# A change to a kernel

A Trainium2 kernel in raw Bass. Each change is traced through the code before it is run; then its result is given, and at the end why.

## The inputs

From the reference program:

~~~python
D_MODEL = 2048
BATCH = 1
SEQ = 512
DEPTH = 1
DEC_BATCH = 8
DEC_SEQ = 1
PAST_LEN = 1024
PAGE_SIZE = 128
N_HEADS = 16
HEAD_DIM = 64
ATTN_WIDTH = N_HEADS * HEAD_DIM
IDX_HEADS = 16
IDX_DIM = 64
TOPK_MAX = 256
POOL_WINDOWS = (2, 4, 8, 16)
POOL_GROUPS = 4
POOL_WIDTH = D_MODEL // 2
POOL_GROUP_WIDTH = POOL_WIDTH // POOL_GROUPS
POOL_STATE_LEN = 15
D_FF = 4 * D_MODEL
Q_BLOCK = 128
EPS = 1e-6
IN_WIDTHS = (ATTN_WIDTH, ATTN_WIDTH, ATTN_WIDTH, IDX_HEADS * IDX_DIM, IDX_DIM, IDX_HEADS, POOL_WIDTH, D_MODEL, D_MODEL)
N_IN = 3 * ATTN_WIDTH + IDX_HEADS * IDX_DIM + IDX_DIM + IDX_HEADS + POOL_WIDTH + 2 * D_MODEL
kernel_name = 'dsa_pool_gated_hybrid'
_drawn_inputs = setup_inputs
def setup_inputs(seed: int = 0) -> dict:
    key = jax.random.key(seed)
    ks = jax.random.split(key, 20)
    f32 = jnp.float32
    n_pages = PAST_LEN // PAGE_SIZE
    n_used = DEC_BATCH * n_pages
    n_pool = n_used + max(1, n_used // 4)
    def nrm(k, shape, scale):
        return jax.random.normal(k, shape, f32) * scale
    page_table = jax.random.permutation(ks[6], n_pool)[:n_used].reshape(DEC_BATCH, n_pages).astype(jnp.int32)
    return {
        'x_prompt': nrm(ks[0], (BATCH, SEQ, D_MODEL), 1.0),
        'x_sample': nrm(ks[1], (DEC_BATCH, DEC_SEQ, D_MODEL), 1.0),
        'cache_k': nrm(ks[2], (DEPTH, n_pool, PAGE_SIZE, N_HEADS, HEAD_DIM), 1.0),
        'cache_v': nrm(ks[3], (DEPTH, n_pool, PAGE_SIZE, N_HEADS, HEAD_DIM), 1.0),
        'cache_kidx': nrm(ks[4], (DEPTH, n_pool, PAGE_SIZE, IDX_DIM), 1.0),
        'state_pool': nrm(ks[5], (DEPTH, DEC_BATCH, POOL_STATE_LEN, POOL_WIDTH), 1.0),
        'page_table': page_table,
        'norm_mix_g': 1.0 + nrm(ks[7], (DEPTH, D_MODEL), 0.1),
        'w_in': nrm(ks[8], (DEPTH, D_MODEL, N_IN), D_MODEL ** -0.5),
        'b_gate': nrm(ks[9], (DEPTH, 2, D_MODEL), 0.1),
        'w_attn_out': nrm(ks[10], (DEPTH, ATTN_WIDTH, D_MODEL), ATTN_WIDTH ** -0.5),
        'w_pool_group': nrm(ks[11], (DEPTH, POOL_GROUPS, POOL_GROUP_WIDTH, POOL_GROUP_WIDTH), POOL_GROUP_WIDTH ** -0.5),
        'pool_scale': 1.0 + nrm(ks[12], (DEPTH, POOL_WIDTH), 0.1),
        'w_pool_out': nrm(ks[13], (DEPTH, POOL_WIDTH, D_MODEL), POOL_WIDTH ** -0.5),
        'w_out': nrm(ks[14], (DEPTH, D_MODEL, D_MODEL), D_MODEL ** -0.5),
        'norm_ffn_g': 1.0 + nrm(ks[15], (DEPTH, D_MODEL), 0.1),
        'w_up': nrm(ks[16], (DEPTH, D_MODEL, D_FF), D_MODEL ** -0.5),
        'w_down': nrm(ks[17], (DEPTH, D_FF, D_MODEL), D_FF ** -0.5),
        'norm_final_g': 1.0 + nrm(ks[18], (D_MODEL,), 0.1),
    }
def setup_inputs(seed=0):
    import zlib
    import numpy as np
    out = dict(_drawn_inputs(seed))
    spreads = {}
    factors = {'b_gate': 2.983}
    for name, (base, spread) in spreads.items():
        noise = np.random.default_rng([zlib.crc32(name.encode()), seed]).standard_normal(out[name].shape)
        drawn = base * np.exp(spread * noise) if base else spread * noise
        out[name] = __import__('jax').numpy.asarray(drawn.astype(out[name].dtype))
    for name, factor in factors.items():
        out[name] = (out[name] * factor).astype(out[name].dtype)
    return out
~~~

## The kernel

This version passes the check below. Parts that the changes do not touch are left out, as marked.

~~~python
from contextlib import ExitStack
import concourse.bass as bass
from concourse import mybir
F32 = mybir.dt.float32
F32R = mybir.dt.float32r
I32 = mybir.dt.int32
U32 = mybir.dt.uint32
ALU = mybir.AluOpType
ACT = mybir.ActivationFunctionType
AX = mybir.AxisListType
P = 128
D = 2048
SEQ = 512
# ... lines 14 to 19 left out
HD = 64
AW = NH * HD
NJ = AW // P
PW = 1024
NSTATE = 15
FF = 4 * D
EPS = 1e-6
KD = D // P
HC = SEQ // 2 + NB // 2
HP = SEQ // 2
# ... lines 30 to 39 left out
N_U = 1
N_QI = N_U + PW // 256
N_GA = N_QI + AW // 256
GA_PAIRS = 4
N_QKV = N_GA + GA_PAIRS
# ... lines 45 to 58 left out
def program(nc, x_prompt, x_sample, cache_k, cache_v, cache_kidx, state_pool, page_table, norm_mix_g, w_in,
# ... lines 60 to 63 left out
    def sem(name):
        return ctx.enter_context(nc.semaphore(name))
    base = (nc.sbuf_base + 31) // 32 * 32
    R1 = 65536
    R2 = R1 + 66560
    R2C = R2 + 33280
    SM = R2 + 66560
    def at(name, shape, dt, off):
        return nc.alloc_sbuf_tensor_at(name, shape, dt, offset=base + off)
# ... lines 73 to 89 left out
    xt = at("xt", [P, 4, D], F32, R2)
    xs = at("xs", [4, 2, D], F32, R2 + 32768)
    mgh = at("mgh", [P, KD, 2, HC], F32R, R2)
    mgl = at("mgl", [P, KD, 2, HC], F32R, R2 + 33280)
    z2h = at("z2h", [P, KD, 2, HC], F32R, R2)
# ... lines 95 to 101 stand in the diff
    BOFF = [0, 128, 384, 768]
    blk_bias = [bias[:, BOFF[i]:BOFF[i] + P * (i + 1)] for i in range(4)]
    ub = at("ub", [P, 3, 528], F32, R2C + 5120)
    wpg = at("wpg", [P, 4, 2, 256], F32, R2C + 11456)
    st = at("st", [NB * NSTATE, PW], F32, R2C + 19648)
    selw = at("selw", [NB * NSTATE, 4, NB], F32, R2C + 23744)
    corr = at("corr", [P, 4, 16], F32, R2C + 23872)
    kiT = at("kiT", [P, SEQ], F32, R2C + 24128)
    wiT = at("wiT", [P, SEQ], F32, R2C + 26176)
    kg = at("kg", [P, 2, 512], F32, R2C + 28224)
    rl = at("rl", [P, 2, SEQ], F32, R2C + 5120)
    kT2 = at("kT2", [P, 2, 512], F32, R2C + 9216)
    rS = at("rS", [P, 512], F32, R2C + 13312)
    w128 = at("w128", [P, NB, NH], F32, R2C + 15360)
    SC = at("SC", [P, 2, NB, 4], F32, R2C + 15872)
# ... lines 117 to 123 stand in the diff
    pr = at("pr", [P, 2, SEQ], F32, R2C + 19456)
    pT = at("pT", [P, 2, SEQ], F32, R2C + 23552)
    on = at("on", [P, 4, P], F32, R2C + 27648)
    kn = at("kn", [P, 4, P], F32, R2C + 29696)
    kv = at("kv", [P, 4, AW], F32, R2C)
    qb = at("qb", [P, 2, AW], F32, R2C + 16384)
    prod = at("prod", [P, AW], F32, R2C + 24576)
    vN = at("vN", [NB, AW], F32, R2C + 28672)
    ident = at("ident", [P, P], F32, SM)
    ones = at("ones", [P, P], F32, SM + 512)
    vecT = at("vecT", [P, 72], F32, SM + 1024)
    gst = at("gst", [P, 2, 2, HC], F32, SM + 1312)
    scS = at("scS", [NB, PAST + 1], F32, SM + 5472)
    gab = at("gab", [P, 2, 2, 2, HC], F32, SM + 1312)
    gax = at("gax", [P, 2, 2, HC], F32, SM + 9632)
    ga = (gab[:, 0], gax)
    gb = gab[:, 1]
    ssum = at("ssum", [P, 2, HC], F32, SM + 9632)
    rvar = at("rvar", [P, 2, HC], F32, SM + 11712)
    Sall = at("Sall", [P, 2, P], F32, SM + 5472)
    pS = at("pS", [P, 257], F32, SM + 6496)
    hmask = at("hmask", [P, NH], F32, SM + 7552)
    bmask = at("bmask", [P, NB], F32, SM + 7616)
# ... lines 147 to 153 stand in the diff
        n = 4
        for s in shape[1:]:
            n *= s
# ... lines 157 to 161 left out
    qS = small("qS", [P, NJ, NB])
    kS = small("kS", [P, NJ, NB])
    vS = small("vS", [P, NJ, NB])
    ws = small("ws", [P, NJ, NB])
    utail = small("utail", [P, NJ, NSTATE])
    qiB = small("qiB", [P, 2, NJ, NB])
# ... lines 168 to 171 left out
    kiNs = small("kiNs", [NB, HD])
# ... lines 173 to 191 left out
    off, top = top, SM + 14170
# ... lines 193 to 199 left out
    idxf = at("idxf", [NB, TOPK_S], F32, R2C + 32256)
    rowf = at("rowf", [NB, TOPK_S], F32, SM + 8576)
    posf = at("posf", [NB, 2, TOPK_S], F32, R2C + 5120)
# ... lines 203 to 208 stand in the diff
    win = w_in[0].rearrange("(k p) n -> p k n", p=P)
    wao = w_attn_out[0].rearrange("(k p) n -> p k n", p=P)
    wpo = w_pool_out[0].rearrange("(k p) n -> p k n", p=P)
# ... lines 212 to 226 left out
    pe_halves = sem("pe_halves")
    drained = [sem("drained0"), sem("drained1")]
# ... lines 229 to 246 left out
    s_kid = sem("indexer_keys_copied_over")
    s_wi = sem("indexer_weights_written")
    s_nt = sem("natural_transposed")
    s_nd = sem("natural_drained")
# ... lines 251 to 258 stand in the diff
    s_kgt = sem("page_keys_transposed")
    s_kgd = sem("page_keys_drained")
    s_isc = sem("indexer_products")
# ... lines 262 to 269 left out
    s_row = sem("rows_computed")
# ... lines 271 to 273 left out
    s_gout = [sem("gates_stored0"), sem("gates_stored1")]
# ... lines 275 to 277 left out
    s_sc = sem("scores_ready")
# ... lines 279 to 339 left out
    class Order:
# ... lines 341 to 345 left out
        def wait(self):
            self.eng.wait_ge(self.s, self.n if self.it is None else self.it * self.per + self.n)
# ... lines 348 to 356 left out
    def wide(u_half):
# ... lines 358 to 365 left out
    STEPS = [(jj, i, hh) for jj in range(2) for i in range(4) for hh in range(2)]
    def qkv_timeline():
        ev = []
        for n, name in enumerate(["q0", "q1", "k0", "k1", "v0", "v1", "g0", "g1"]):
            for s in range(16):
                ev.append((16 * n + s, "unit", (n, s)))
            ev.append((16 * n + 16.5, "drain", (n, name)))
        for x in range(TOP_PER):
            ev.append((16.6 + 16 * (x // 3) + 0.1 * (x % 3), "top", x))
        for jj in range(2):
# ... lines 376 to 399 left out
    def _(sp):
        sp.dma_start(xs[:, :, :], xsm).then_inc(s_x[4], 16)
        sp.dma_start(xt[:, 0, :], xpr[:, 0, :]).then_inc(s_x[0], 16)
        for r, v in ((0, norm_mix_g), (16, norm_ffn_g)):
            sp.dma_start(vec[r:r + 16, :], v[0].rearrange("(k p) -> k p", p=P)).then_inc(s_vec, 16)
        sp.dma_start(vec[32:64, :], b_gate[0].rearrange("g (k p) -> (g k) p", p=P)).then_inc(s_vec, 16)
        sp.dma_start(vec[64:72, :], pool_scale[0].rearrange("(k p) -> k p", p=P)).then_inc(s_vec, 16)
        for t in range(1, 4):
            sp.dma_start(xt[:, t, :], xpr[:, t, :]).then_inc(s_x[t], 16)
        def slot_free(n):
            sp.wait_ge(lo_done, n * 2 - 2)
        def load(n, par, dst, src):
            sp.dma_start(dst, src).then_inc(raw_in[par], 16)
# ... lines 413 to 418 left out
        sp.dma_start(tabI[:, :], page_table).then_inc(s_tab, 16)
        with nc.allow_non_contiguous_dma(reason="64 table entries"):
            for g in range(NPG):
                sp.dma_start(tabG[16 * g:16 * g + 16, :],
                             page_table[:, g:g + 1].rearrange("b g -> g b").to_broadcast([16, NB])).then_inc(s_tabg, 16)
        sp.dma_start(st[:, :], st_in.rearrange("b r c -> (b r) c")).then_inc(s_st, 16)
        sp.wait_ge(s_xT, KD)
        sp.dma_start(wpg[:, :, :, :], w_pool_group[0].rearrange("g (k p) n -> p g k n", p=P)).then_inc(s_wpg, 16)
        sp.dma_start(pool_sample[0, :, 0:NSTATE - 1, :], st_in[:, 1:NSTATE, :]).then_inc(s_sto, 16)
        for m in range(1, 4):
            slot_free(N_U + m)
            load(N_U + m, (N_U + m) % 2, wide_dst((N_U + m) % 2), win[:, :, OFF_U + 256 * m:OFF_U + 256 * m + 256])
        with sp.Fori(0, 2) as it:
            for k in range(2):
                n = it * 2 + (N_QI + k)
                slot_free(n)
                par = (N_QI + k) % 2
                load(n, par, wide_dst(par), win[:, :, bass.ds(it * 512 + (OFF_QI + 256 * k), 256)])
        with sp.Fori(0, GA_PAIRS // 2) as it:
            for k in range(2):
                n = it * 2 + (N_GA + k)
                slot_free(n)
                par = (N_GA + k) % 2
                load(n, par, wide_dst(par), win[:, :, bass.ds(it * 512 + (OFF_G + 256 * (GATES_A + k)), 256)])
        with sp.Fori(0, QKV_IT) as it:
            for k, o in enumerate((OFF_Q, OFF_K, OFF_V, OFF_G + 256 * GATES_Q)):
                n = it * 4 + (N_QKV + k)
                slot_free(n)
                par = (N_QKV + k) % 2
                load(n, par, wide_dst(par), win[:, :, bass.ds(it * 256 + o, 256)])
# ... lines 449 to 454 stand in the diff
            for k in range(2):
                n = it * 2 + (N_C + k)
                slot_free(n)
                par = (N_C + k) % 2
                for f, w in enumerate((wao, wpo)):
                    sp.dma_start(tall_dst(par)[:, :, 256 * f:256 * f + 256],
                                 w[:, :, bass.ds(it * 512 + 256 * k, 256)]).then_inc(raw_in[par], 16)
        with sp.Fori(0, D_PAIRS // 2) as it:
# ... lines 463 to 467 left out
        with sp.Fori(0, E_GROUPS) as it:
# ... lines 469 to 478 left out
        sp.wait_ge(pe_halves, 2 * (2 * N_E + (E_GROUPS - 1) * 2 * E_PAIRS + 2 * UP_PAIRS))
        sp.dma_start(gfin[:, :], norm_final_g.rearrange("(o d) -> o d", o=1).to_broadcast([P, D])).then_inc(s_gf, 16)
        for t in range(5):
            sp.wait_ge(s_yn, t + 1)
            if t < 4:
                sp.dma_start(y_prompt[0, P * t:P * t + P, :], yrow[:, t % 2, :]).then_inc(s_yo[t % 2], 16)
            else:
                sp.dma_start(y_sample[:, 0, :], yrow[0:NB, 0, :]).then_inc(s_yo[0], 16)
        sp.wait_ge(s_yo[0], 48)
        sp.wait_ge(s_yo[1], 32)
        sp.wait_ge(s_sto, 16)
# ... lines 490 to 496 left out
    def _(act):
        def split_high(u, kind="wide", it=None, per=0):
            n = u // 2
            due = landed(n)
            if it is None:
                act.wait_ge(raw_in[n % 2], due)
                if u > 2:
                    act.wait_ge(pe_halves, 2 * (u - 1))
            else:
                act.wait_ge(raw_in[n % 2], it * (landed(n + per // 2) - due) + due)
                act.wait_ge(pe_halves, it * (2 * per) + 2 * (u - 1))
            act.activation(part(hi, kind, u), raw_unit(kind, u), ACT.Copy).then_inc(hi_done, 1)
# ... lines 509 to 515 left out
        for n, (row, q, rows_, arrived) in enumerate(X_ROWS):
            if arrived is not None:
# ... lines 518 to 528 left out
        for a, b, src in PIECES:
            ins = act.activation(part(hi, "wide", 1)[:, :, a:b], rx[:, :, src], ACT.Copy)
        ins.then_inc(hi_done, 2)
        act.wait_ge(s_vecd, 1)
        for m in range(KD):
            act.wait_ge(s_xT, m + 1)
# ... lines 535 to 565 stand in the diff
                act.wait_ge(s_ssc, b - 1)
            act.activation(kT2[:, b % 2, :], AB[:, 2, :], ACT.Copy).then_inc(s_kgd, 1)
        def gate(u, slot, stored, bias_ap, dst, it=None, per=0):
            if it is None:
                act.wait_ge(pe_halves, 2 * (u + 1))
            else:
                act.wait_ge(pe_halves, it * (2 * per) + 2 * (u + 1))
            act.wait_ge(s_gout[slot], stored + 16)
            hold()
            act.activation(gst[:, slot, :, :], PP[:, u % 2, :, 0:HC], ACT.Sigmoid, bias=bias_ap)\
                .then_inc(drained[u % 2], 1)
            if it is None:
                act.wait_ge(drained[u % 2], u // 2 + 1)
            else:
                act.wait_ge(drained[u % 2], it * (per // 2) + (u // 2 + 1))
            act.dma_start(dst, rows(gst[:, slot, :, :])).then_inc(s_gout[slot], 16)
        with act.Fori(0, GA_PAIRS // 2) as it:
            for k in range(4):
                split_high(2 * N_GA + k + 1, "wide", it, 4)
                gate(2 * N_GA + k, k % 2, it * 32 + 16 * (k // 2), vecT[:, bass.ds(it * 4 + (32 + k), 1)],
                     g_dram[it * 4 + k], it, 4)
        with act.Fori(0, QKV_IT) as it:
# ... lines 588 to 593 stand in the diff
                         vecT[:, bass.ds(it * 2 + (32 + 2 * GATES_Q + s), 1)],
                         g_dram[it * 2 + (2 * GATES_Q + s)], it, 8)
                elif kind == "turn":
                    jj, i, hh = STEPS[x]
# ... lines 598 to 600 left out
                elif kind == "knat":
                    act.wait_ge(s_a3d, it * A3_PER + (A3_AT[(kind, x)] + 2))
                    act.dma_start(kout[:, :, bass.ds(it * 256 + P * x, P)], kn[:, :, :]).then_inc(s_ko, 16)
                elif kind == "vnat":
                    act.wait_ge(s_a3d, it * A3_PER + (A3_AT[(kind, x)] + 2))
                    act.dma_start(vout[:, :, bass.ds(it * 256 + P * x, P)], vn[:, x, :, :]).then_inc(s_vo, 16)
        for m in range(2 * GB_PAIRS):
            u = 2 * N_GB + m
            split_high(u + 1, "wide" if m < 2 * GB_PAIRS - 1 else "tall")
            gate(u, m % 2, 16 * (GA_PAIRS + QKV_IT + m // 2), vecT[:, 32 + 2 * GATES_B + m:33 + 2 * GATES_B + m],
                 g_dram[2 * GATES_B + m])
            if m == 8:
                act.wait_ge(s_smx, 1)
                act.activation(pS[:, :], pS[:, :], ACT.Exp, scale=HD ** -0.5, bias=nm[:, 0:1],
                               accum_out=rs[:, 0:1]).then_inc(s_sex, 1)
        act.wait_ge(pe_halves, 4 * N_C)
# ... lines 617 to 622 stand in the diff
            act.dma_start(ga[par].rearrange("p m f c -> p m (f c)"),
                          g_dram[bass.ds(c * 2, 2)].rearrange("m p c -> p m c")).then_inc(s_ga[par], 16)
        def load_gates_b(c):
            act.dma_start(gb.rearrange("p m f c -> p m (f c)"),
                          g_dram[bass.ds(c * 2 + KD, 2)].rearrange("m p c -> p m c")).then_inc(s_gb, 16)
        act.wait_ge(s_gout[0], 16 * (KD + 1))
        act.wait_ge(s_gout[1], 16 * (KD + 1))
# ... lines 630 to 632 left out
        def split_next(k, it):
            if isinstance(it, int):
                u = 4 * it + k + 1
                split_high(2 * N_C + u, "tall" if u < 2 * C_PAIRS else "wide")
            else:
                split_high(2 * N_C + k + 1, "tall", it, 4)
        def merge(it, kk, more):
# ... lines 640 to 642 left out
            for e in range(2):
                act.wait_ge(s_m, it * 4 + (2 * kk + e + 1))
                hold()
                act.activation(mgh[:, it * 4 + (2 * kk + e), :, :], ga[kk][:, e, :, :], ACT.Copy).then_inc(s_mh, 1)
# ... lines 647 to 667 left out
        def residual(k, it, last, end=False):
# ... lines 669 to 674 left out
            act.activation(h[:, it * 4 + k, :, :], AB[:, 0:2, 0:HC], ACT.Copy).then_inc(s_xrd, 1)
            if not last:
                residual_in(it * 4 + (k + 2), k % 2)
            if end:
                act.wait_ge(pe_halves, 4 * N_E)
                for m in range(2):
                    ffn_high(m)
            act.wait_ge(drained[k % 2], it * 2 + (DR_D + k // 2 + 1))
            hold()
            act.activation(sq[:, k % 2, :, :], h[:, it * 4 + k, :, :], ACT.Square).then_inc(s_hsq, 1)
        act.wait_ge(pe_halves, 4 * N_D)
# ... lines 686 to 695 left out
        def group(it, last):
            for c in range(2 * E_PAIRS):
# ... lines 698 to 704 left out
                if c < 2 * UP_PAIRS:
                    act.wait_ge(pe_halves, it * (4 * E_PAIRS) + 2 * (2 * N_E + c + 1))
                    act.activation(gab[:, 0, c % 2, :, :], PP[:, c % 2, :, 0:HC], ACT.Relu)\
                        .then_inc(drained[c % 2], 1)
                    act.wait_ge(s_rq, it * NJ + (c + 1))
                    act.activation(fh[:, c, :, :], gab[:, 1, c % 2, :, :], ACT.Copy).then_inc(s_fh, 1)
# ... lines 711 to 726 left out
    def _(pool):
        def split_low(u, kind="wide", it=None, per=0):
            pool.wait_ge(hi_done, u + 1 if it is None else it * per + (u + 1))
            pool.tensor_tensor(part(lo, kind, u), raw_unit(kind, u), part(hi, kind, u).bitcast(F32), ALU.subtract)\
                .then_inc(lo_done, 1)
# ... lines 732 to 743 left out
        for g in range(4):
            v = selw[:, g, :]
            pool.affine_select(out=v, in_=v, compare_op=ALU.is_ge, fill=0.0, base=(2 << g) - 16,
                               pattern=[[-NSTATE, NB]], channel_multiplier=1).then_inc(p_ord, 1)
            n += 1
            pool.wait_ge(p_ord, n)
            ins = pool.affine_select(out=v, in_=v, compare_op=ALU.is_ge, fill=0.0, base=NSTATE - 1,
                                     pattern=[[NSTATE, NB]], channel_multiplier=-1)
# ... lines 752 to 754 left out
        for a, b, src in PIECES:
            ins = pool.tensor_tensor(part(lo, "wide", 1)[:, :, a:b], rx[:, :, src],
                                     part(hi, "wide", 1)[:, :, a:b].bitcast(F32), ALU.subtract)
        ins.then_inc(lo_done, 2)
        split_low(2)
# ... lines 760 to 762 left out
        pool.wait_ge(p_ord, n)
        def causal(i):
            v = blk_bias[i][:, P * i:P * i + P]
# ... lines 766 to 773 stand in the diff
            pool.indirect_dma_start(out=kg[:, b % 2, :], out_offset=None, in_=kic_rows,
                                    in_offset=bass.IndirectOffsetOnAxis(ap=gidI[:, b:b + 1], axis=0))\
                .then_inc(s_kg[b % 2], 16)
# ... lines 777 to 786 stand in the diff
        for b in range(2, NB):
            gather_ki(b)
        with pool.Fori(0, GA_PAIRS // 2) as it:
            for k in range(4):
                split_low(2 * N_GA + k + 1, "wide", it, 4)
        with pool.Fori(0, QKV_IT) as it:
            for k in range(8):
                split_low(2 * N_QKV + k + 1, "wide", it, 8)
# ... lines 795 to 809 left out
        for m in range(2 * GB_PAIRS):
            if m < 2 * GB_PAIRS - 1:
                split_low(2 * N_GB + m + 1)
# ... lines 813 to 868 left out
    def _(dve):
        order = Order(dve, v_ord)
        then = order.then
        def halves(t):
            return t.rearrange("p (f c) -> p f c", f=2)
# ... lines 874 to 888 left out
        dve.tensor_copy(vecT[:, :], PP[:, 1, 1, 0:72]).then_inc(s_vecd, 1)
        dve.wait_ge(s_vecd, 1)
        for m in range(KD):
            dve.wait_ge(s_zh, m + 1)
            dve.scalar_tensor_tensor(out=zl[:, m, :, :], in0=x_banks(m), scalar=vecT[:, m:m + 1],
                                     in1=zh[:, m, :, :].bitcast(F32), op0=ALU.mult, op1=ALU.subtract)\
# ... lines 895 to 905 left out
        then(dve.tensor_tensor(dlt[:, 1:NPG], tabF[:, 1:NPG], tabF[:, 0:NPG - 1], ALU.subtract))
        then(dve.tensor_scalar(dlt[:, 1:NPG], dlt[:, 1:NPG], -1.0, float(PAGE), ALU.add, ALU.mult))
        for k in range(3):
            order.mark(dve.memset(ub[:, k, 0:16], 0.0))
        order.wait()
# ... lines 911 to 917 stand in the diff
        dve.tensor_scalar(wS[WI, :].rearrange("p (f c) -> p f c", f=2), PP[WI, 1, :, HP:HC], sc, None, ALU.mult)\
            .then_inc(drained[1], 1)
# ... lines 920 to 927 left out
        def group_out(g):
            dve.wait_ge(s_grp, g + 1)
            for e in range(2):
                ins = dve.tensor_scalar(poolT[:, 2 * g + e, :, :], AB[:, 2 * e:2 * e + 2, 0:HC],
                                        vecT[:, 64 + 2 * g + e:65 + 2 * g + e], None, ALU.mult)
            ins.then_inc(s_grpd, 1)
        ki_natural()
        for j in range(NJ):
            u, g = 2 * N_U + j, j // 2
            w = 2 << g
            dve.wait_ge(pe_halves, 2 * (u + 1))
            order.mark(dve.tensor_copy(halves(ub[:, 0, 16:528]), PP[:, u % 2, :, 0:HP]))
            dve.tensor_copy(uS[:, j, :].rearrange("p (f c) -> p f c", f=2), PP[:, u % 2, :, HP:HC])\
                .then_inc(drained[u % 2], 1)
            dve.wait_ge(drained[u % 2], u // 2 + 1)
            order.mark(dve.tensor_copy(utail[:, j, :], ub[:, 0, 528 - NSTATE:528]))
# ... lines 944 to 950 left out
            order.mark(dve.scalar_tensor_tensor(out=poolT[:, j, :, 0:HP], in0=halves(ub[:, cur, 16:528]),
                                                scalar=1.0 / w, in1=halves(ub[:, 0, 16:528]), op0=ALU.mult,
                                                op1=ALU.subtract))
            then(dve.tensor_tensor(ws[:, j, :], ws[:, j, :], uS[:, j, :], ALU.add))
            dve.scalar_tensor_tensor(out=poolT[:, j, :, HP:HC], in0=ws[:, j, :].rearrange("p (f c) -> p f c", f=2),
                                     scalar=1.0 / w, in1=uS[:, j, :].rearrange("p (f c) -> p f c", f=2),
# ... lines 957 to 974 stand in the diff
        for c in range(48):
            i, hd = 1 + c // 16, c % 16
            w = P * (i + 1)
            col = wN[:, i, (hd % 2) * 8 + hd // 2:(hd % 2) * 8 + hd // 2 + 1]
            dve.wait_ge(s_irl, c + 1)
            if hd == 0:
# ... lines 981 to 1008 left out
        for i in range(1, 4):
            dve.wait_ge(s_msk, i + 1)
            with dve.Fori(0, TOPK_P // 8) as it:
                dve.max(m8[:, :], blk_bias[i])
                dve.drain()
                dve.match_replace(blk_bias[i], m8[:, :], blk_bias[i], TAKEN)
                dve.drain()
# ... lines 1016 to 1019 left out
        with dve.Fori(0, QKV_IT) as it:
            order.enter(it, 16)
# ... lines 1022 to 1030 stand in the diff
                    dve.max(m8[0:NB, :], scS[:, :])
                    dve.drain()
                    dve.max_index(i8[:, :], m8[0:NB, :], scS[:, :])
                    dve.drain()
                    dve.match_replace(scS[:, :], m8[0:NB, :], scS[:, :], TAKEN)
                    dve.tensor_copy(idxf[:, bass.ds(it * (8 * TOP_PER) + 8 * x, 8)], i8[:, :])
                    dve.drain()
                elif kind in ("knat", "vnat"):
# ... lines 1039 to 1042 left out
                elif kind == "score":
                    jj, i, hh = STEPS[x]
                    w = P * (i + 1)
                    dve.wait_ge(s_sc, it * 16 + (x + 1))
                    dve.memset(dheld[:, x:x + 1], 0.0)
                    dve.tensor_tensor_reduce(out=pr[:, x % 2, 0:w], in0=AB[:, x % 2, 0:w], in1=blk_bias[i],
                                             scale=-(HD ** -0.5), scalar=3e38, op0=ALU.add, op1=ALU.min,
                                             accum_out=nm[:, x % 2:x % 2 + 1]).then_inc(s_mx, 1)
                elif kind == "turn":
                    jj, i, hh = STEPS[x]
# ... lines 1053 to 1056 left out
                elif kind == "pv":
                    jj, i, hh = STEPS[x]
# ... lines 1059 to 1062 left out
                elif kind == "oT":
                    jj, i, hh = STEPS[x]
# ... lines 1065 to 1079 left out
        ins.then_inc(s_row, 1)
# ... lines 1081 to 1111 left out
        dve.tensor_scalar(nm[:, 0:1], nm[:, 1:2], -(HD ** -0.5), None, ALU.mult).then_inc(s_smx, 1)
# ... lines 1113 to 1124 left out
        dve.tensor_tensor(prod[:, :].rearrange("p (h d) -> p h d", d=HD),
                          AB[:, 2:4, :].rearrange("p f (h d) -> p (f h) d", d=HD),
                          hmask[:, :].unsqueeze(2).to_broadcast([P, NH, HD]), ALU.mult).then_inc(s_so, 1)
# ... lines 1128 to 1132 left out
        for j in range(2 * NJ):
            full, high, low = (attnT, ath, atl) if j < NJ else (poolT, plh, pll)
            dve.wait_ge(s_ch, j + 1)
            dve.tensor_tensor(low[:, j % NJ, :, :], full[:, j % NJ, :, :], high[:, j % NJ, :, :].bitcast(F32),
                              ALU.subtract).then_inc(s_cl, 1)
        with dve.Fori(0, C_PAIRS // 2) as it:
            for kk in range(2):
                for f in range(2):
# ... lines 1141 to 1143 left out
                    for e in range(2):
                        dve.wait_ge(pe_halves, it * 8 + (2 * u + 1 + e))
                        dve.tensor_tensor(g[:, e, :, :], PP[:, e, :, 0:HC], g[:, e, :, :], ALU.mult)\
                            .then_inc(drained[e], 1)
                for e in range(2):
                    dve.wait_ge(drained[e], it * 4 + (N_C + 2 * kk + 2))
# ... lines 1150 to 1156 left out
        dve.wait_ge(pe_halves, 4 * N_D)
        dve.wait_ge(s_ml, KD)
        then(dve.memset(ssum[:, :, :], 0.0))
        def add_product(k, it):
            dve.wait_ge(s_xrd, it * 4 + (k + 2))
            dve.wait_ge(pe_halves, it * 8 + 2 * (2 * N_D + k + 1))
            hm = h[:, it * 4 + k, :, :]
            dve.tensor_tensor(hm, PP[:, k % 2, :, 0:HC], hm, ALU.add).then_inc(drained[k % 2], 1)
# ... lines 1165 to 1176 left out
        for m in range(KD):
            if m == 3:
                add_squares(3, KD // 4 - 1)
            if m == KD - 1:
                dve.wait_ge(drained[1], DR_D + D_PAIRS)
# ... lines 1182 to 1188 left out
        with dve.Fori(0, E_GROUPS) as it:
            order.enter(it, 2 * UP_PAIRS)
            for c in range(2 * UP_PAIRS):
                dve.wait_ge(drained[c % 2], it * (UP_PAIRS + 2 * DN_PAIRS) + (DR_E + c // 2 + 1))
# ... lines 1193 to 1197 left out
                dve.tensor_tensor(fl[:, c, :, :], gab[:, 1, c % 2, :, :], fh[:, c, :, :].bitcast(F32),
                                  ALU.subtract).then_inc(s_fl, 1)
                dve.wait_ge(s_fl, it * NJ + (c + 1))
            for c in range(2 * DN_PAIRS):
                u = 2 * N_E + 2 * UP_PAIRS + c
                for e in range(2):
                    hm = h[:, 2 * c + e, :, :]
                    dve.wait_ge(pe_halves, it * (4 * E_PAIRS) + (2 * u + 1 + e))
                    dve.tensor_tensor(hm, PP[:, e, :, 0:HC], hm, ALU.add).then_inc(drained[e], 1)
            last = UP_PAIRS + 2 * DN_PAIRS
            for e in range(2):
                dve.wait_ge(drained[e], it * last + (DR_E + last))
            order.leave(E_GROUPS)
        dve.tensor_copy(hS[:, :, :].rearrange("p m (f c) -> p m f c", f=2), h[:, :, :, HP:HC]).then_inc(s_hs, 1)
# ... lines 1212 to 1224 left out
    def _(pe):
        def at_(it, a, b):
            return b if it is None else it * a + b
        def unit(u, kind, moving, tiles_before, it=None, per=0, dper=0, hooks=None, ready=None,
                 counts=2):
            pe.wait_ge(lo_done, at_(it, per, u + 1))
            h_w, l_w = part(hi, kind, u), part(lo, kind, u)
            nk, cols = (KD, 1) if kind == "wide" else (8, 2)
            for e in range(cols):
                slot = u % 2 if kind == "wide" else e
                nb = tiles_before[slot] if kind == "wide" else tiles_before[slot]
                if it is not None or nb:
                    pe.wait_ge(drained[slot], at_(it, dper, nb))
                for k in range(nk):
                    if ready:
                        ready(k)
                    mh, ml = moving(k)
                    for n, (w, a) in enumerate(((h_w, mh), (h_w, ml), (l_w, mh))):
                        for f in range(2):
                            mm = pe.matmul(PP[:, slot, f, 0:HC], w[:, k, P * e:P * e + P], a[:, f, :],
                                           start=(k == 0 and n == 0), stop=(k == nk - 1 and n == 2))
                    if k == nk - 1:
# ... lines 1247 to 1252 stand in the diff
            return [(u + 1) // 2, u // 2]
        pe.wait_ge(s_const, 1)
        pe.wait_ge(s_vec, 64)
        pe.transpose(PP[:, 1, 1, 0:72], vec[:, :], ident[0:72, 0:72]).then_inc(s_vecT, 1)
        pe.wait_ge(s_xn, 6)
        def x_turn(m):
# ... lines 1259 to 1264 left out
            for f in range(2):
                mm = pe.transpose(bank[:, f, HP:HC], xs[:, f, c], ident[0:4, 0:4])
# ... lines 1267 to 1269 left out
        unit(1, "wide", z, [0, 0], ready=lambda k: pe.wait_ge(s_zl, k + 1), counts=4,
             hooks={m - 3: (lambda m=m: x_turn(m)) for m in range(3, KD)})
# ... lines 1272 to 1278 left out
        def naturals_ki():
            pe.wait_ge(drained[0], 1)
            pe.wait_ge(drained[1], 1)
            for t in range(4):
                pe.transpose(AB[:, 0, HD * t:HD * t + HD], kiT[0:HD, P * t:P * t + P], ident[0:HD, 0:HD])
                pe.transpose(AB[:, 0, 320 + NH * t:320 + NH * t + NH], wiT[WI, P * t:P * t + P], ident[WI, WI])
            pe.transpose(AB[0:NB, 0, 256:320], kiS[0:HD, :], ident[0:HD, 0:HD])
            pe.transpose(AB[0:NB, 0, 384:400], wS[WI, :], ident[WI, WI]).then_inc(s_nt, 1)
        def pool_group(g):
            pe.wait_ge(s_mix, 2 * g + 2)
            pe.wait_ge(s_wpg, 16)
            if g == 0:
                pe.wait_ge(s_nd, 1)
                pe.wait_ge(s_wsd, 1)
            else:
                pe.wait_ge(s_grpd, g)
            for e in range(2):
                for f in range(2):
                    for k in range(2):
                        mm = pe.matmul(AB[:, 2 * e + f, 0:HC], wpg[:, g, k, P * e:P * e + P],
                                       poolT[:, 2 * g + k, f, :], start=(k == 0), stop=(k == 1))
            mm.then_inc(s_grp, 1)
# ... lines 1301 to 1310 stand in the diff
        for j in range(NJ):
            mm = pe.transpose(AB[0:NB, 2 + j // 4, P * (j % 4):P * (j % 4) + P], uS[:, j, :], ident[:, :])
        mm.then_inc(s_nt, 1)
# ... lines 1314 to 1327 stand in the diff
        pe.wait_ge(s_irl, 48)
        pe.wait_ge(s_qib, 32)
        def turn_ki(b):
# ... lines 1331 to 1337 left out
        for b in range(NB):
# ... lines 1339 to 1341 left out
            for c in range(4):
                for r in range(2):
                    mm = pe.matmul(AB[:, r, 64 * b + 16 * c:64 * b + 16 * c + 16],
                                   kT2[HD * r:HD * r + HD, b % 2, P * c:P * c + P],
                                   qiB[HD * r:HD * r + HD, :, :, b].rearrange("p r j -> p (r j)"), start=True,
# ... lines 1347 to 1352 left out
        pe.matmul(AB[0:NB, 0, 0:P], kiS[0:HD, :], qiB[0:HD, :, :, :].rearrange("p r j b -> p (r j b)"), start=True,
                  stop=True).then_inc(s_sst, 1)
        with pe.Fori(0, GA_PAIRS // 2) as it:
            for k in range(4):
                unit(2 * N_GA + k, "wide", z, before(2 * N_GA + k), it, 4, 2)
        pe.wait_ge(s_ssd, 1)
        with pe.Fori(0, QKV_IT) as it:
            def a3_turn(kind, x):
                pe.wait_ge(s_a3d, it * A3_PER + (A3_AT[(kind, x)] + 1))
            def side(kind, x):
                if kind == "knat":
                    a3_turn(kind, x)
                    pe.wait_ge(drained[x % 2], it * 4 + ((2 * N_QKV + 2 + x) // 2 + 1))
                    for t in range(4):
                        mm = pe.transpose(AB[:, 3, P * t:P * t + P], kT[:, x, P * t:P * t + P], ident[:, :])
                    mm.then_inc(s_a3, 1)
                elif kind == "vnat":
                    a3_turn(kind, x)
                    pe.wait_ge(drained[x % 2], it * 4 + ((2 * N_QKV + 4 + x) // 2 + 1))
                    for t in range(4):
                        mm = pe.transpose(AB[:, 3, P * t:P * t + P], vT[:, P * t:P * t + P], ident[:, :])
                    mm.then_inc(s_a3, 1)
                elif kind == "score":
# ... lines 1376 to 1383 stand in the diff
                    pe.wait_ge(s_ptd, it * 16 + (x + 1))
                    for t in range(i + 1):
                        mm = pe.transpose(AB[:, 2, P * t:P * t + P], pr[:, x % 2, P * t:P * t + P], ident[:, :])
                    mm.then_inc(s_pt, 1)
                elif kind == "pv":
                    jj, i, hh = STEPS[x]
                    a3_turn(kind, x)
                    pe.wait_ge(s_ptd, it * 16 + (x + 2))
                    for t in range(i + 1):
                        mm = pe.matmul(AB[:, 3, 0:HD], pT[:, x % 2, P * t:P * t + P],
                                       vn[:, jj, t, HD * hh:HD * hh + HD], start=(t == 0), stop=(t == i))
                    mm.then_inc(s_a3, 1)
                elif kind == "oT":
                    jj, i, hh = STEPS[x]
                    a3_turn(kind, x)
                    pe.transpose(AB[:, 3, 0:P], on[:, i, :], ident[:, :]).then_inc(s_a3, 1)
            events = [(k, x) for _, k, x in TIMELINE if k not in ("drain", "top")]
            groups, unit_of = {}, None
            for k, x in events:
                if k == "unit":
# ... lines 1404 to 1407 left out
            for n in range(8):
                hooks = {s: (lambda g=groups[(n, s)]: [side(k, x) for k, x in g]) for s in range(16) if groups[(n, s)]}
                unit(2 * N_QKV + n, "wide", z, before(2 * N_QKV + n), it, 8, 4, hooks)
        def rows_turn():
            pe.wait_ge(s_row, 1)
# ... lines 1413 to 1467 left out
        def merge_in(f):
            high, low = ((ath, atl), (plh, pll))[f]
# ... lines 1470 to 1500 left out
        def group(it, first):
            for c in range(2 * UP_PAIRS):
                def ready(k):
                    pe.wait_ge(s_z2l, k + 1)
                unit(2 * N_E + c, "wide", lambda k: (z2h[:, k], z2l[:, k]), [DR_E + (c + 1) // 2, DR_E + c // 2], it,
                     2 * E_PAIRS, per, ready=ready if first and c == 0 else None,
                     hooks={8: square_sums} if first and c == 0 else None)
# ... lines 1508 to 1516 left out
        for e in range(2):
            pe.wait_ge(drained[e], DR_E + E_GROUPS * per)
# ... lines 1519 to 1551 left out
~~~

## The check

Each version is built for the chip and then run in the instruction-level simulator with its race detector on. The run must end, and the outputs must be finite and agree with the reference within bounds. A version can fail by a data race, a semaphore race, a deadlock, NaN or inf, wrong values, a read of memory that it has not written, or a refusal by the build. The simulator fills memory that was never written with NaN and refuses most reads of bytes that still belong to an earlier tile.

## Change 1, to the kernel above

~~~diff
--- before.py
+++ after.py
@@ -95,7 +95,8 @@
     z2l = at("z2l", [P, KD, 2, HC], F32R, R2 + 33280)
     gfin = at("gfin", [P, D], F32, R2)
     ysq = at("ysq", [P, D], F32, R2 + 8192)
-    qiT = at("qiT", [P, NJ, SEQ], F32, R2)
+    qih = at("qih", [P, NJ, SEQ], F32R, R2)
+    qil = at("qil", [P, NJ, SEQ], F32R, R2 + 16640)
     attnT = at("attnT", [P, NJ, 2, HC], F32, R2)
     poolT = at("poolT", [P, NJ, 2, HC], F32, R2 + 16640)
     bias = at("bias", [P, 1280], F32, R2C)
@@ -117,7 +118,12 @@
     wd = at("wd", [P, NB, NH], F32, R2C + 16128)
     snt = at("snt", [NB, NH, NB], F32, R2C + 16640)
     kin = at("kin", [P, 4, HD], F32, SM + 5472)
-    qT = at("qT", [P, 2, SEQ], F32, R2C + 5120)
+    kih = at("kih", [P, SEQ], F32R, SM + 1312)
+    kil = at("kil", [P, SEQ], F32R, SM + 1312 + 2048)
+    qh = at("qh", [P, 2, SEQ], F32R, R2C + 5120)
+    ql = at("ql", [P, 2, SEQ], F32R, R2 + 16640)
+    kh = at("kh", [P, 2, SEQ], F32R, R2 + 20736)
+    kl = at("kl", [P, 2, SEQ], F32R, R2 + 24832)
     kT = at("kT", [P, 2, SEQ], F32, R2C + 9216)
     vT = at("vT", [P, SEQ], F32, R2C + 13312)
     vn = at("vn", [P, 2, 4, P], F32, R2C + 15360)
@@ -147,7 +153,7 @@
     pz = at("pz", [P, 2, NB, P], F32, R2C + 16384)
     vec = at("vec", [72, P], F32, SM + 5472)
     uNs = at("uNs", [NB, PW], F32, R2C + 19648)
-    uNp = gst[0:NSTATE].rearrange("p s f c -> p (s f c)")[:, 0:PW]
+    uNp = at("uNp", [NSTATE, PW], F32, R2C + 9216)
     off, top = SM + 9632, SM + 9632 + 4160
     def small(name, shape, dt=F32):
         nonlocal off
@@ -203,6 +209,7 @@
     PP = ctx.enter_context(nc.psum_tensor("PP", [P, 2, 2, 512], F32))
     AB = ctx.enter_context(nc.psum_tensor("AB", [P, 4, 512], F32))
     g_dram = nc.dram_tensor("gates_scratch", [4 * KD // 2, P, 2 * HC], F32, kind="Internal").ap()
+    p_dram = nc.dram_tensor("pooling_scratch", [P, NJ * 2 * HC], F32, kind="Internal").ap()
     q_dram = nc.dram_tensor("q_scratch", [NB, AW], F32, kind="Internal").ap()
     sn_dram = nc.dram_tensor("snew_scratch", [NB, NH], F32, kind="Internal").ap()
     pn_dram = nc.dram_tensor("pnew_scratch", [NB, NH], F32, kind="Internal").ap()
@@ -251,8 +258,12 @@
     s_mix = sem("pool_mixed")
     s_grp = sem("pool_group_multiplied")
     s_grpd = sem("pool_group_drained")
-    s_ut = sem("u_tails_written")
-    s_qi = sem("indexer_queries_written")
+    s_ps = [sem(f"pool_group_stored{g}") for g in range(4)]
+    s_pl = sem("pooling_outputs_in")
+    s_kih = sem("indexer_keys_high")
+    s_kil = sem("indexer_keys_low")
+    s_qih = sem("indexer_queries_high")
+    s_qkh = sem("query_or_key_high")
     s_qib = sem("indexer_queries_copied_over")
     s_gid = sem("page_rows_ready")
     s_kg = [sem("page_keys_in0"), sem("page_keys_in1")]
@@ -449,6 +460,9 @@
         for m in range(GB_PAIRS):
             n = N_GB + m
             slot_free(n)
+            if m == 2:
+                sp.wait_ge(s_row, 1)
+                sp.dma_start(poolT[:, :, :, :].rearrange("p j f c -> p (j f c)"), p_dram).then_inc(s_pl, 16)
             c = OFF_G + 256 * (GATES_B + m)
             load(n, n % 2, wide_dst(n % 2), win[:, :, c:c + 256])
         with sp.Fori(0, C_PAIRS // 2) as it:
@@ -535,31 +549,43 @@
             act.activation(zh[:, m, :, :], x_banks(m), ACT.Copy, scale=vecT[:, m:m + 1]).then_inc(s_zh, 1)
             if m == 5:
                 split_high(2)
-        act.wait_ge(drained[1], 1)
-        act.dma_start(kiT[HD:P, :], kiT[0:HD, :]).then_inc(s_kid, 16)
+        def queries_high(j):
+            act.wait_ge(pe_halves, 2 * (2 * N_QI + j + 1))
+            act.activation(qih[:, j, :].rearrange("p (f c) -> p f c", f=2), PP[:, j % 2, :, 0:HP], ACT.Copy)\
+                .then_inc(s_qih, 1)
+        act.wait_ge(pe_halves, 4)
+        act.activation(kih[0:HD, :].rearrange("p (f c) -> p f c", f=2), PP[0:HD, 1, :, 0:HP], ACT.Copy)\
+            .then_inc(s_kih, 1)
+        act.wait_ge(s_kih, 1)
+        act.dma_start(kih[HD:P, :].bitcast(F32), kih[0:HD, :].bitcast(F32)).then_inc(s_kid, 16)
+        act.wait_ge(s_kil, 1)
+        act.dma_start(kil[HD:P, :].bitcast(F32), kil[0:HD, :].bitcast(F32)).then_inc(s_kid, 16)
         for u in range(2 * N_U + 1, 2 * N_QI):
             split_high(u)
             if u == 2 * N_U + 2:
                 act.wait_ge(s_nd, 1)
                 act.dma_start(kiout, kin[:, :, :]).then_inc(s_ko, 16)
                 act.dma_start(kidx_sample[0, :, 0, :], kiNs[:, :]).then_inc(s_vo, 16)
-        with act.Fori(0, 2) as it:
-            for k in range(4):
-                split_high(2 * N_QI + k, "wide", it, 4)
+        for j in range(NJ):
+            split_high(2 * N_QI + j)
+            if j:
+                queries_high(j - 1)
+        split_high(2 * N_GA)
+        queries_high(NJ - 1)
         act.wait_ge(drained[0], N_GA)
         act.wait_ge(drained[1], N_GA)
         act.dma_start(qiB[HD:P, 0, :, :], qiB[0:HD, 0, :, :]).then_inc(s_qib, 16)
         act.dma_start(qiB[0:HD, 1, :, :], qiB[HD:P, 1, :, :]).then_inc(s_qib, 16)
         act.wait_ge(s_nd, 2)
-        act.dma_start(pool_prompt[0, 0], uNp).then_inc(s_gout[0], 16)
+        act.dma_start(pool_prompt[0, 0], uNp[:, :]).then_inc(s_gout[0], 16)
         act.dma_start(pool_sample[0, :, NSTATE - 1, :], uNs[:, :]).then_inc(s_gout[1], 16)
-        split_high(2 * N_GA)
         for c in range(48):
             act.wait_ge(s_isc, c + 1)
             if c >= 2:
                 act.wait_ge(s_iac, c - 1)
             w = P * (1 + c // 16 + 1)
             act.activation(rl[:, c % 2, 0:w], AB[:, c % 2, 0:w], ACT.Relu).then_inc(s_irl, 1)
+        act.wait_ge(s_gout[0], 16)
         for b in range(NB):
             act.wait_ge(s_kgt, b + 1)
             if b >= 2:
@@ -588,6 +614,11 @@
             for t, kind, x in TIMELINE:
                 if kind == "unit" and x[1] == 1:
                     split_high(2 * N_QKV + x[0] + 1, "wide", it, 8)
+                elif kind == "drain" and x[0] < 4:
+                    jj = x[0] % 2
+                    act.wait_ge(pe_halves, it * 16 + 2 * (2 * N_QKV + x[0] + 1))
+                    act.activation((qh if x[0] < 2 else kh)[:, jj, :].rearrange("p (f c) -> p f c", f=2),
+                                   PP[:, jj, :, 0:HP], ACT.Copy).then_inc(s_qkh, 1)
                 elif kind == "drain" and x[0] >= 6:
                     s = x[0] - 6
                     gate(2 * N_QKV + x[0], s, it * 16 + 16 * GA_PAIRS,
@@ -617,6 +648,7 @@
         act.wait_ge(s_att, 2)
         for j in range(NJ):
             act.activation(ath[:, j, :, :], attnT[:, j, :, :], ACT.Copy).then_inc(s_ch, 1)
+        act.wait_ge(s_pl, 16)
         for j in range(NJ):
             act.activation(plh[:, j, :, :], poolT[:, j, :, :], ACT.Copy).then_inc(s_ch, 1)
         def load_gates_a(c, par):
@@ -766,8 +798,15 @@
             pool.affine_select(out=v, in_=v, compare_op=ALU.is_ge, fill=NEG, base=0, pattern=[[-1, P]],
                                channel_multiplier=1).then_inc(s_msk, 1)
         causal(0)
+        def store_group(g):
+            pool.wait_ge(s_grpd, g + 1)
+            c = 2 * g * 2 * HC
+            pool.dma_start(p_dram[:, c:c + 4 * HC], poolT[:, 2 * g:2 * g + 2, :, :].rearrange("p j f c -> p (j f c)"))\
+                .then_inc(s_ps[g], 16)
         for u in range(2 * N_U + 1, 2 * N_QI):
             split_low(u)
+            if u in (2 * N_U + 4, 2 * N_U + 6):
+                store_group((u - 2 * N_U) // 2 - 2)
         def gather_ki(b):
             if b >= 2:
                 pool.wait_ge(s_kgt, b - 1)
@@ -777,10 +816,10 @@
         pool.wait_ge(s_gid, 1)
         gather_ki(0)
         gather_ki(1)
-        with pool.Fori(0, 2) as it:
-            for k in range(4):
-                split_low(2 * N_QI + k, "wide", it, 4)
-        split_low(2 * N_GA)
+        for u in range(2 * N_QI, 2 * N_GA + 1):
+            split_low(u)
+            if u in (2 * N_QI, 2 * N_QI + 2):
+                store_group(2 + (u - 2 * N_QI) // 2)
         for i in range(1, 4):
             pool.wait_ge(s_iac, 16 * i)
             causal(i)
@@ -911,7 +950,10 @@
         dve.wait_ge(s_zl, KD)
         dve.memset(dheld[:, 0:1], 0.0).then_inc(drained[0], 1)
         dve.wait_ge(pe_halves, 4)
+        dve.wait_ge(s_kih, 1)
         dve.tensor_copy(halves(kiT[0:HD, :]), PP[0:HD, 1, :, 0:HP])
+        dve.tensor_tensor(halves(kil[0:HD, :]), PP[0:HD, 1, :, 0:HP], halves(kih[0:HD, :]).bitcast(F32), ALU.subtract)\
+            .then_inc(s_kil, 1)
         dve.tensor_copy(kiS[0:HD, :].rearrange("p (f c) -> p f c", f=2), PP[0:HD, 1, :, HP:HC])
         sc = (NH ** -0.5) * (HD ** -0.5)
         dve.tensor_scalar(halves(wiT[WI, :]), PP[WI, 1, :, 0:HP], sc, None, ALU.mult)
@@ -957,18 +999,19 @@
                                      op0=ALU.mult, op1=ALU.subtract).then_inc(s_mix, 1)
             if j in (2, 4, 6):
                 group_out(j // 2 - 1)
-        with dve.Fori(0, 2) as it:
-            for k in range(4):
-                u = 2 * N_QI + k
-                dve.wait_ge(pe_halves, it * 8 + 2 * (u + 1))
-                dve.tensor_copy(halves(qiT[:, it * 4 + k, :]), PP[:, u % 2, :, 0:HP])
-                dve.tensor_copy(qiB[0:HD, 0, it * 4 + k, :].rearrange("p (f c) -> p f c", f=2),
-                                PP[0:HD, u % 2, :, HP:HC])
-                dve.tensor_copy(qiB[HD:P, 1, it * 4 + k, :].rearrange("p (f c) -> p f c", f=2),
-                                PP[HD:P, u % 2, :, HP:HC]).then_inc(drained[u % 2], 1)
-        group_out(3)
+        for j in range(NJ):
+            u = 2 * N_QI + j
+            dve.wait_ge(s_ps[j // 2], 16)
+            dve.wait_ge(s_qih, j + 1)
+            dve.tensor_tensor(halves(qil[:, j, :]), PP[:, u % 2, :, 0:HP], halves(qih[:, j, :]).bitcast(F32),
+                              ALU.subtract)
+            dve.tensor_copy(qiB[0:HD, 0, j, :].rearrange("p (f c) -> p f c", f=2), PP[0:HD, u % 2, :, HP:HC])
+            dve.tensor_copy(qiB[HD:P, 1, j, :].rearrange("p (f c) -> p f c", f=2), PP[HD:P, u % 2, :, HP:HC])\
+                .then_inc(drained[u % 2], 1)
+            if j == 0:
+                group_out(3)
         dve.wait_ge(s_nt, 2)
-        dve.tensor_copy(uNp, AB[0:NSTATE, 0:2, :].rearrange("p f c -> p (f c)"))
+        dve.tensor_copy(uNp[:, :], AB[0:NSTATE, 0:2, :].rearrange("p f c -> p (f c)"))
         dve.tensor_copy(uNs[:, :], AB[0:NB, 2:4, :].rearrange("p f c -> p (f c)")).then_inc(s_nd, 1)
         dve.tensor_tensor(wd[WI, :, :], ident[WI, WI].unsqueeze(1).to_broadcast([NH, NB, NH]),
                           wS[WI, :].unsqueeze(2).to_broadcast([NH, NB, NH]), ALU.mult).then_inc(s_wbc, 1)
@@ -1022,9 +1065,15 @@
             for t, kind, x in TIMELINE:
                 if kind == "drain" and x[0] < 6:
                     u, jj = 2 * N_QKV + x[0], x[0] % 2
-                    big, few = {"q": (qT[:, jj, :], qS), "k": (kT[:, jj, :], kS), "v": (vT[:, :], vS)}[x[1][0]]
+                    big, few = {"q": (None, qS), "k": (kT[:, jj, :], kS), "v": (vT[:, :], vS)}[x[1][0]]
                     dve.wait_ge(pe_halves, it * 16 + 2 * (u + 1))
-                    dve.tensor_copy(halves(big), PP[:, u % 2, :, 0:HP])
+                    if big is not None:
+                        dve.tensor_copy(halves(big), PP[:, u % 2, :, 0:HP])
+                    if x[0] < 4:
+                        high, low = ((qh, ql), (kh, kl))[x[0] // 2]
+                        dve.wait_ge(s_qkh, it * 4 + (x[0] + 1))
+                        dve.tensor_tensor(halves(low[:, jj, :]), PP[:, jj, :, 0:HP], halves(high[:, jj, :]).bitcast(F32),
+                                          ALU.subtract)
                     dve.tensor_copy(few[:, it * 2 + jj, :].rearrange("p (f c) -> p f c", f=2),
                                     PP[:, u % 2, :, HP:HC]).then_inc(drained[u % 2], 1)
                 elif kind == "top":
@@ -1247,6 +1296,10 @@
                         mm.then_inc(pe_halves, counts if kind == "wide" else 1)
                     if hooks and e == 0 and k in hooks:
                         hooks[k]()
+        def split_product(out, sta, stas, mov, movs):
+            for n, (a, b) in enumerate(((0, 0), (1, 0), (0, 1))):
+                mm = pe.matmul(out, sta(stas[a]), mov(movs[b]), start=(n == 0), stop=(n == 2))
+            return mm
         def z(k):
             return zh[:, k], zl[:, k]
         def before(u):
@@ -1301,10 +1354,9 @@
         for j in range(NJ):
             hooks = {2: state_windows, 5: naturals_ki} if j == 0 else {12: (lambda g=j // 2 - 1: pool_group(g))} if j in (2, 4, 6) else None
             unit(2 * N_U + j, "wide", z, before(2 * N_U + j), hooks=hooks)
-        with pe.Fori(0, 2) as it:
-            for k in range(4):
-                unit(2 * N_QI + k, "wide", z, before(2 * N_QI + k), it, 4, 2)
-        pool_group(3)
+        for j in range(NJ):
+            unit(2 * N_QI + j, "wide", z, before(2 * N_QI + j),
+                 hooks={2: lambda: pool_group(3)} if j == 1 else None)
         pe.wait_ge(s_grpd, 4)
         for j in range(NJ):
             pe.transpose(AB[0:NSTATE, j // 4, P * (j % 4):P * (j % 4) + P], utail[:, j, :], ident[:, :])
@@ -1314,14 +1366,14 @@
         pe.wait_ge(drained[0], N_GA)
         pe.wait_ge(drained[1], N_GA)
         pe.wait_ge(s_nd, 2)
-        pe.wait_ge(s_kid, 16)
+        pe.wait_ge(s_kid, 32)
         for c in range(48):
             i, hd = 1 + c // 16, c % 16
             r = HD * (hd % 2)
             if c >= 2:
                 pe.wait_ge(s_irl, c - 1)
-            pe.matmul(AB[:, c % 2, 0:P * (i + 1)], qiT[r:r + HD, hd // 2, P * i:P * i + P],
-                      kiT[r:r + HD, 0:P * (i + 1)], start=True, stop=True).then_inc(s_isc, 1)
+            split_product(AB[:, c % 2, 0:P * (i + 1)], lambda t: t[r:r + HD, hd // 2, P * i:P * i + P], (qih, qil),
+                          lambda t: t[r:r + HD, 0:P * (i + 1)], (kih, kil)).then_inc(s_isc, 1)
         pe.wait_ge(s_wbc, 1)
         pe.matmul(AB[:, 3, 0:NB * NH], ones[WI, :], wd[WI, :, :].rearrange("p b h -> p (b h)"), start=True,
                   stop=True).then_inc(s_wbd, 1)
@@ -1376,8 +1428,8 @@
                     jj, i, hh = STEPS[x]
                     pe.wait_ge(s_mx, it * 16 + max(x, 1))
                     r = HD * hh
-                    pe.matmul(AB[:, x % 2, 0:P * (i + 1)], qT[r:r + HD, jj, P * i:P * i + P],
-                              kT[r:r + HD, jj, 0:P * (i + 1)], start=True, stop=True).then_inc(s_sc, 1)
+                    split_product(AB[:, x % 2, 0:P * (i + 1)], lambda t: t[r:r + HD, jj, P * i:P * i + P], (qh, ql),
+                                  lambda t: t[r:r + HD, jj, 0:P * (i + 1)], (kh, kl)).then_inc(s_sc, 1)
                 elif kind == "turn":
                     jj, i, hh = STEPS[x]
                     pe.wait_ge(s_ex, it * 16 + (x + 1))
~~~

### Trace

1. Hunks in order.
- `qih`/`qil` replace `qiT`. Each is 8*512*4 = 16384 bytes, at R2 and R2+16640, so `qil` lies on `poolT`.
- `kih`/`kil` are at SM+1312 and SM+3360, on `gst`. `qh` takes `qT`'s place; `ql`, `kh`, `kl` are at R2+16640, +20736, +24832.
- `uNp` moves to R2C+9216 (4096 bytes). New `p_dram`. New semaphores `s_ps[4]`, `s_pl`, `s_kih`, `s_kil`, `s_qih`, `s_qkh`; `s_ut` and `s_qi` go.
- SP reloads `poolT` at m == 2 of the GB loop.
- ACT: `queries_high`, `kih` with two DMAs, an unrolled QI loop, `s_gout[0]` wait, `qh`/`kh` copies, `s_pl` wait.
- Pool: `store_group`, unrolled QI splits.
- DVE: `kil`, `qil`, `group_out(3)` after j == 0, `ql`/`kl`.
- PE: `split_product`, unrolled QI units with `pool_group(3)` hooked in unit j == 1, `s_kid` 32, both score products split.

2. Does `qil` overwrite pooling results not yet stored? A `poolT` group is 2*2*260*4 = 4160 bytes. `qil[j]` begins 2048*j into it. j=0,1 end at 4096, in group 0. j=2 covers 4096..6144, groups 0 and 1, and waits `s_ps[1]` after `s_ps[0]`. j=4 covers 8192..10240, groups 1 and 2, after `s_ps[2]`. j=6 covers 12288..14336, groups 2 and 3, after `s_ps[3]`; j=7 ends at 16384. Every byte overwritten has been stored; `dve.wait_ge(s_ps[j // 2], 16)` closes it. PE's reads precede `s_grp`, hence `group_out` and the store.

3. Can the stores deadlock? N_U=1, N_QI=5, N_GA=9. Pool stores g=0 after `split_low(6)`, g=1 after 8, g=2 after 10, g=3 after 12. For g=3 it waits `s_grpd` 4, so DVE's `group_out(3)` after j=0, so PE's `pool_group(3)` in unit 11 at k=2. Unit 11 needs `lo_done` 12, posted by `split_low(11)`, before the stall. The hook needs `s_mix` 8 and `s_grpd` 3, from the preceding loop. For g=0, `split_high(6)` already needed unit 4, whose k=12 hook ran group 0. The chain moves. Columns c = 4*g*HC, width 4*HC, tile `p_dram` exactly.

4. Reload: is `p_dram` complete and the region free? DVE waited for all four `s_ps` before its `s_row`, and SP waits `s_row`. In each trip DVE also waits `s_sc` for all 16 steps, so PE has finished reading `ql`, `kh`, `kl` before `s_row`. ACT's `plh` copies wait `s_pl` 16, and DVE's low halves wait `s_ch`. The reload is ordered. Some lines between the loop and `s_row` are left out.

5. `kih`/`kil`: ACT copies PP slot 1 after `pe_halves` 4 and posts `s_kih`. DVE takes `dve.wait_ge(s_kih, 1)` before its first read of that slot, the `kiT` copy. The Trainium skill on PSUM says that two different engines may not be in one bank and quadrant together, ScalarE read against VectorE read included, and nothing in the hardware arbitrates. Here the wait precedes both DVE reads, so they are kept apart. Both duplicate DMAs wait on their source's semaphore, and PE waits the full 32. `gst` is first written in the GA loop, after ACT has waited `s_isc` 48, so the keys are no longer needed.

6. Query halves: ACT reads `PP[:, j % 2, :, 0:HP]` after `pe_halves` 2*(10+j+1). DVE takes `dve.wait_ge(s_qih, j + 1)` before any read of the slot, then posts `drained`. So PE cannot overwrite under ACT, and the two readers are serial. For j=0 the values are 22 and 1, for j=3 28 and 4, for j=7 36 and 8. `split_high(2*N_GA)` needs 34 and then `queries_high(7)` needs 36; PE reaches both.

7. `uNp` at R2C+9216..13312 lies on the end of `ub`, on `wpg` (from 11456) and on `kT2`. DVE writes it after `s_nt` 2, which PE posts after its last `wpg` read and after its wait for `s_grpd` 4; `ub` is DVE's own, and DVE posts that `s_grpd` 4 after its last `ub` reads. ACT writes `kT2` only after `act.wait_ge(s_gout[0], 16)`. Closed by that added line.

8. `qh` is now written by ACT over `rl`. ACT itself waited `s_iac` only to 46. PE waits `s_ssd` before the QKV loop, and ACT's first `qh` write waits for unit 2*N_QKV of that loop. The line posting `s_ssd` is left out; its printed name and place suggest DVE after the 48 accumulations.

9. QKV drains, names 0 to 3, slots u % 2 = jj. ACT: `act.wait_ge(pe_halves, it * 16 + 2 * (2 * N_QKV + x[0] + 1))`, then it reads `PP[:, jj, :, 0:HP]` into `qh` or `kh` and posts `s_qkh`. DVE waits the same `pe_halves` value.
- q0, q1 (x[0] = 0, 1): `big` is None, so DVE's first read follows `dve.wait_ge(s_qkh, it * 4 + (x[0] + 1))`. Serial.
- k0, k1 (x[0] = 2, 3): `big` is `kT[:, jj, :]`. DVE executes `dve.tensor_copy(halves(big), PP[:, u % 2, :, 0:HP])` before the `s_qkh` wait.

Does anything order that copy against ACT's `kh` copy? N_QKV = 9+4 = 13. At it = 0, k0, both release on `pe_halves` 2*(26+3) = 58; k1 on 60. `s_qkh` 3 is awaited only afterwards. ACT waits for no DVE completion of this drain. So both read `PP[:, 0, 0:2, 0:256]`, both banks, all quadrants, released by one increment. The same holds for every later trip, at 16 more per trip.

10. Could earlier work on one engine separate them? ACT comes from an earlier split or a `knat` store, DVE from its previous event; neither is an ordering edge between these two reads. Each streams 512 elements per partition, several hundred nanoseconds by the skill's cost table, so a common start overlaps. This is a PSUM bank conflict. v drains (4, 5) have no ACT read, gates (6, 7) no DVE read.

11. Remaining places. `ql` in1 is SBUF and in0 PSUM: one PSUM tensor input, legal. `split_product` gives start on n=0 and stop on n=2, with three terms; the low-by-low term is dropped, as `unit` does. The bank c % 2 always pairs with row r = 64*(c % 2), and x % 2 with hh, so no two row tiles share a bank. For next-trip reuse, ACT's `qh` write waits for a unit of the new trip, after all of PE's scores of the old trip. Before jj=0 scores, PE's drain waits cover the low halves written ahead of `drained`; the exact TIMELINE slots are left out.

12. Weighing. Deadlock, storage reuse and arithmetic all close on the printed lines. The one open fault is the k drain: `tensor_copy(halves(big), ...)` stands ahead of the `s_qkh` wait, leaving a ScalarE read and a VectorE read of the same banks unordered, first met in the first QKV trip at k0. Both are reads, so the values would agree in a checker that looks only at writes, which leaves some chance of passing. The forecast is a PSUM bank conflict there.

Verdict before the run: it fails with a data race (chance of passing: 37 in 100).

### Result

The version failed with a data race.

~~~text
PsumBankConflict: PSUM bank conflict (core 0): DVE READ(PP) and the earlier Activation READ(PP) both use PSUM bank 0, partitions 0-31, and nothing orders them: the earlier instruction is Activation instruction #160 and engine DVE is only synchronized with Activation instructions through #158.
Prior Instruction I-1008 : ACT Activation wait:S[pe_halves]>=R[Activation_tmp_1005] out=[dt.float32r@kh_99_set:[[1024, 128], [1, 512]]] in=[dt.float32@PP_set:[[2048, 128], [512, 2], [1, 256]], 0, 1, 0] func=ActivationFunctionType.Copy  update:S[query_or_key_high]++1
Current Instruction I-3165 : DVE TensorCopy wait:S[pe_halves]>=R[DVE_tmp_3162] out=[dt.float32@kT_101_set:[[1024, 128], [1, 512]]] in=[dt.float32@PP_set:[[2048, 128], [512, 2], [1, 256]]] 
~~~

## Trying a fix

Step 9 found it: ACT's I-1008 writes `kh` and DVE's I-3165 writes `kT`, both reading `PP` behind `pe_halves` alone. DVE knows Activation through #158, the read is #160. The `s_qkh` wait must precede `tensor_copy(halves(big), ...)`; the `kih` and `qih` drains already wait first.

~~~diff
--- before.py
+++ after.py
@@ -1068,9 +1068,10 @@
                     big, few = {"q": (None, qS), "k": (kT[:, jj, :], kS), "v": (vT[:, :], vS)}[x[1][0]]
                     dve.wait_ge(pe_halves, it * 16 + 2 * (u + 1))
+                    if x[0] < 4:
+                        dve.wait_ge(s_qkh, it * 4 + (x[0] + 1))
                     if big is not None:
                         dve.tensor_copy(halves(big), PP[:, u % 2, :, 0:HP])
                     if x[0] < 4:
                         high, low = ((qh, ql), (kh, kl))[x[0] // 2]
-                        dve.wait_ge(s_qkh, it * 4 + (x[0] + 1))
                         dve.tensor_tensor(halves(low[:, jj, :]), PP[:, jj, :, 0:HP], halves(high[:, jj, :]).bitcast(F32),
                                           ALU.subtract)
~~~

For x[0] = 2 and 3 the copy into `kT` now follows `s_qkh` at 4*it+3 and 4*it+4, so ACT's read is complete first. The count is unchanged and ACT needs nothing from the moved copy, so no new cycle of waits arises. The `v` drains keep their order. The remaining risk is a later fault that this stop hid, most likely in the `poolT` reload or in reuse around left-out lines; the printed waits appear to cover both. Chance of passing: 84 in 100.

The patched version passed the check.

The run confirms that the patched version has no conflict that the simulator reports, and that the reload and the storage reuse hold there; it was not run on a chip. The patch cures the fault: the `kT` copy follows ACT's `kh` read. It gives up only the overlap of those two reads, which was the fault, and keeps every split product. No other printed drain needs the change.

## Why change 1 failed

The rule is the one on the Trainium skill's PSUM page: two engines may not be in one bank and quadrant at once, a ScalarE read with a VectorE read included. Its measurements show an error and mostly wrong data in colliding reads, so on a chip the overlap could put wrong values into `kT` or `kh`. Before the change no `kh` copy existed, and DVE alone read these drains in the printed lines.

The trace in hindsight. The forecast was right. Step 9 decided it, finding that the `kT` copy precedes the `s_qkh` wait; 58 and 60 recount correctly. Step 5 miscounts in "the wait precedes both DVE reads": five printed DVE reads of slot 1 follow it (`kiT`, `kil`, `kiS`, `wiT`, `wS`), all still protected. Step 12 is false in "storage reuse and arithmetic all close on the printed lines": step 8 leaves the post of `s_ssd` to a left-out line and step 4 leaves lines before `s_row` unseen. The patched version, which differs only in the place of this wait, settles for the simulator the doubts of steps 4, 8 and 11.

To carry over. When a change adds a second engine's read of a PSUM slot, check that every access of the other engine that could meet it in the same bank and quadrant is ordered before or after the new read, and not just the access that stands next to the use of the new result.
